# A change to a kernel

A Trainium2 kernel in Tile for eight cores. Each change is traced through the code before it is run; then its result is given, and at the end why.

## The inputs

From the reference program:

~~~python
D_MODEL = 1024
BATCH = 1
SEQ = 512
DEPTH = 2
GRID_W = 64
CTX_LEN = 256
Q_BLOCK = 128
ROPE_THETA = 10000.0
EPS = 1e-6
N_MOD = 6
N_BRANCH = 3
CONV_DIM = 512
CONV_WIDTH = 31
MLA_HEADS = 8
MLA_Q_RANK = 384
MLA_KV_RANK = 256
MLA_NOPE = 64
MLA_ROPE = 32
MLA_V = 64
MLA_QK = MLA_NOPE + MLA_ROPE
GQA_HEADS = 8
GQA_KV_HEADS = 2
GQA_HEAD_DIM = 64
GQA_GROUP = GQA_HEADS // GQA_KV_HEADS
D_FF = 2816
FFN_CONV_WIDTH = 3
MLA_SCALE = MLA_QK ** -0.5
GQA_SCALE = GQA_HEAD_DIM ** -0.5
SECTION_WIDTHS = (2 * CONV_DIM, MLA_Q_RANK, MLA_KV_RANK, MLA_ROPE,
                  GQA_HEADS * GQA_HEAD_DIM, GQA_KV_HEADS * GQA_HEAD_DIM, GQA_KV_HEADS * GQA_HEAD_DIM,
                  N_BRANCH * D_MODEL)
IN_COLS = 2 * CONV_DIM + MLA_Q_RANK + MLA_KV_RANK + MLA_ROPE + (GQA_HEADS + 2 * GQA_KV_HEADS) * GQA_HEAD_DIM + N_BRANCH * D_MODEL
kernel_name = 'hybrid_conv_mla_gqa_dit_trunk'
~~~

The reference program's inputs, by name, type and shape, before any split over the cores:

~~~text
x: bfloat16 [1, 512, 1024]
c: bfloat16 [1, 1024]
ctx: bfloat16 [1, 256, 1024]
c_ctx: bfloat16 [1024]
w_mod: bfloat16 [2, 1024, 6144]
b_mod: bfloat16 [2, 6144]
g_norm1: bfloat16 [2, 1024]
g_norm2: bfloat16 [2, 1024]
w_in: bfloat16 [2, 1024, 5536]
b_gate: bfloat16 [2, 3072]
conv_dw_w: bfloat16 [2, 31, 512]
conv_dw_b: bfloat16 [2, 512]
conv_ln_g: bfloat16 [2, 512]
conv_ln_b: bfloat16 [2, 512]
w_conv_out: bfloat16 [2, 512, 1024]
g_q_a: bfloat16 [2, 384]
w_q_b: bfloat16 [2, 384, 768]
g_kv_a: bfloat16 [2, 256]
w_kv_b: bfloat16 [2, 256, 1024]
g_mla_q: bfloat16 [2, 96]
g_mla_k: bfloat16 [2, 96]
w_mla_o: bfloat16 [2, 512, 1024]
g_gqa_q: bfloat16 [2, 64]
g_gqa_k: bfloat16 [2, 64]
w_gqa_o: bfloat16 [2, 512, 1024]
w_out: bfloat16 [2, 1024, 1024]
w_up: bfloat16 [2, 1024, 5632]
ffn_dw_w: bfloat16 [2, 3, 5632]
ffn_dw_b: bfloat16 [2, 5632]
w_down: bfloat16 [2, 2816, 1024]
~~~

## The kernel

This version passes the check below. Parts that the changes do not touch are left out, as marked.

~~~python
import ml_dtypes
import numpy as np
import concourse.bass as bass
from concourse import mybir
AF = mybir.ActivationFunctionType
ALU = mybir.AluOpType
AX = mybir.AxisListType
BF = mybir.dt.bfloat16
F32 = mybir.dt.float32
F16 = mybir.dt.float16
FR = mybir.dt.float32r
EIGHT = ("core_a", "core_b", "hbm")
EPS = 1e-6
FB = (128, 128, 96)
# ... lines 15 to 31 left out
def build_consts():
# ... lines 33 to 35 left out
    sel[64:128, 1] = 1.0
    rows = np.repeat(np.arange(8), 64).astype(np.float32)
    cols = np.tile(np.arange(64), 8).astype(np.float32)
    own = np.zeros((8, 96, 192), np.float32)
    own[:, :32, 0:32] = 1.0
    own[:, :32, 64:128] = 1.0
# ... lines 42 to 55 stand in the diff
        K(tc, ins, outs, es).run()
class K:
    def __init__(self, tc, ins, outs, es):
        self.tc, self.nc, self.ins, self.outs = tc, tc.nc, ins, outs
        self.const = es.enter_context(tc.sbuf_pool(name="const", bufs=1))
        self.wp = es.enter_context(tc.sbuf_pool(name="wts", bufs=1))
        self.ex = es.enter_context(tc.sbuf_pool(name="exch", bufs=1))
        self.wk = es.enter_context(tc.sbuf_pool(name="work", bufs=1))
        self.wk2 = es.enter_context(tc.sbuf_pool(name="work2", bufs=2))
# ... lines 65 to 72 stand in the diff
        self.view = {}
    def big(self, dtype=F32):
        return self.pb.tile([128, 512], F32, name="big", tag="big")
    def small(self, dtype=F32, cols=512):
        return self.pb.tile([128, cols], dtype, name="sml", tag="big")
    def dst(self, name, shape, dtype=F16):
        if name not in self.dsts:
            self.dsts[name] = self.ex.tile(shape, dtype, name=name)
        return self.dsts[name]
    def gather(self, out, in_, pat, rearr=False, sizes=None):
        cc = self.cc
        sem = cc.sems[self.nsem]
        self.nsem += 1
        kw = {"rearrange": pat, "sizes": sizes} if rearr else {"repeat": pat}
        inc = cc.remote_dma_broadcast_einops(out, in_, remote_sem=sem, **kw)
        cc.wait_inc(sem, inc, acquire=[out])
    def rsq(self, out, ssq, scale, n, P=128):
        nc = self.nc
        v = self.wk2.tile([128, 32], F32, name="rsqv")
        nc.vector.tensor_scalar(v[0:P, 0:n], ssq, scale, EPS, ALU.mult, ALU.add)
        nc.gpsimd.tensor_tensor(out, v[0:P, 0:n], self.nhalf[0:P, 0:n], ALU.pow)
    def setup(self):
        nc, ins, const = self.nc, self.ins, self.const
# ... lines 96 to 100 left out
        self.ident = self.c1[:, 0:128]
# ... lines 102 to 104 left out
        self.identh = const.tile([128, 128], F16, name="identh")
# ... lines 106 to 110 left out
        self.nhalf = const.tile([128, 32], F32, name="nhalf")
# ... lines 112 to 114 left out
        self.ones = const.tile([128, 1], BF, name="ones")
# ... lines 116 to 122 left out
        xin = self.wk.tile([128, 6, 128], BF, name="xin")
# ... lines 124 to 129 left out
        pt = self.small(BF, 1024)
# ... lines 131 to 133 left out
        th = const.tile([128, 16], F32, name="thc")
        nc.scalar.activation(th[:], self.p1[:, 0:16], AF.Tanh, scale=0.5)
        sc = const.tile([128, 16], F32, name="scf")
        nc.vector.scalar_tensor_tensor(sc[:], th[:], 1.0, self.p1[:, 0:16], ALU.add, ALU.mult)
        self.sc = const.tile([128, 8, 2, 2], BF, name="sc")
        scv = sc[:].rearrange("p (s k) -> p k s", s=2)
# ... lines 140 to 153 stand in the diff
    def load_wmod(self, l, between=lambda: None):
        nc, ins = self.nc, self.ins
        w = self.wp.tile([128, 8, 768], BF, name="w_mod", tag="modup")
        if l:
            self.hold(w)
        src = ins["w_mod"][l].rearrange("(k p) c -> p k c", p=128)
        for k in range(0, 8, 2):
            nc.sync.dma_start(out=w[:, k:k + 2, :], in_=src[:, k:k + 2, :])
            between()
        self.wmod[l] = w
# ... lines 164 to 168 left out
    def param_loads(self):
        nc, ins, const, pid = self.nc, self.ins, self.const, self.pid
# ... lines 171 to 176 left out
        self.own = const.tile([96, 192], F32, name="own")
        yield
        ld(out=self.own[:], in_=self.do[bass.ds(pid, 1), :, :].rearrange("a p c -> (a p) c"))
        for nm, c0, w in (("g_mla_q", 0, 96), ("g_mla_k", 96, 96), ("g_gqa_q", 192, 64), ("g_gqa_k", 256, 64)):
# ... lines 181 to 186 left out
        for i, nm in enumerate(("conv_dw_b", "conv_ln_g", "conv_ln_b")):
# ... lines 188 to 194 left out
        nc, const = self.nc, self.const
        pt = self.small(BF, 1024)
# ... lines 197 to 204 left out
        on = const.tile([1, 96], BF, name="onerow")
# ... lines 206 to 211 left out
        nc, const = self.nc, self.const
        for br, P in (("m", 97), ("g", 65)):
# ... lines 214 to 217 left out
        for S in (self.C, self.X):
# ... lines 219 to 221 left out
    def P(self, l, nm, i=0, half=False, P=128):
        c = {"bg": 3 * l + i, "dwb": 6 + l, "lng": 8 + l, "lnb": 10 + l, "qa": 12 + 3 * l + i, "kva": 18 + 2 * l + i,
             "fw": 22 + i + 6 * l, "fb": 58 + i + 2 * l}[nm]
        t = self.p2h if half else self.p2
        return t[0:P, c:c + 1]
    def mods(self, l):
        nc = self.nc
        w = self.wmod[l]
        ps = self.small()
        for k in range(8):
            for b in range(6):
                nc.tensor.matmul(ps[:, 4 * b:4 * b + 4], w[:, k, 128 * b:128 * b + 128], self.sc[:, k].rearrange("p a s -> p (a s)"), start=(k == 0 and b == 0), stop=(k == 7 and b == 5))
        pay = self.wk.tile([128, 6, 2], F32, name="modpay")
        bm = self.p1[:, 16 + 6 * l:22 + 6 * l]
        pv = ps[:, 0:24].rearrange("p (b a s) -> p b a s", a=2, s=2)
        nc.vector.tensor_tensor(pay[:], pv[:, :, 0, :], bm.unsqueeze(2).to_broadcast([128, 6, 2]), ALU.add)
        nc.vector.tensor_tensor(pay[:], pv[:, :, 1, :], pay[:], ALU.add)
        allm = self.dst(f"modall{l}", [128, 8, 12], F32)
        self.gather(allm[:], pay[:].rearrange("p b s -> p (b s)"), "R p f -> S p R f")
        if not hasattr(self, "vpid"):
            self.vpid = nc.vector.partition_id()
        m = self.const.tile([128, 6, 2], F32, name=f"mod{l}")
        view = allm[:].rearrange("p r f -> p (r f)").rearrange("p (j r s) -> p j r s", r=8, s=2)
        nc.vector.tensor_copy(m[:].unsqueeze(2), view[:, :, bass.ds(self.vpid, 1), :])
        A = self.const.tile([128, 2, 2], F32, name=f"modA{l}")
        for i, (j, g) in enumerate(((1, 28), (4, 30))):
            nc.vector.tensor_scalar(A[:, i, :], m[:, j, :], 1.0, self.p1[:, g + l:g + l + 1], ALU.add, ALU.mult)
        g1h = self.const.tile([128, 2], F32, name=f"g1h{l}")
        nc.vector.tensor_scalar(g1h[:], m[:, 2, :], 0.5, None, ALU.mult)
        self.mod[l] = m, A, g1h
# ... lines 252 to 259 left out
        nc, ins = self.nc, self.ins
# ... lines 261 to 273 left out
        glu = self.wtile("w_glu", [128, 8, 128], hold)
# ... lines 275 to 277 left out
        nc, ins, pid = self.nc, self.ins, self.pid
        g = self.wtile("w_gate", [128, 8, 384])
# ... lines 280 to 284 left out
        wo = self.wtile("w_o", [128, 8, 128])
        nc.sync.dma_start(out=wo[0:64], in_=ins["w_mla_o"][l].rearrange("(k p) c -> p k c", p=64))
        nc.sync.dma_start(out=wo[64:128], in_=ins["w_gqa_o"][l].rearrange("(k p) c -> p k c", p=64))
        wout = self.wtile("w_out", [128, 8, 128])
        nc.sync.dma_start(out=wout[:], in_=ins["w_out"][l].rearrange("(k p) c -> p k c", p=128))
    def weights_d(self, l):
        nc, ins, pid = self.nc, self.ins, self.pid
        up = self.wtile("w_up", [128, 8, 2, 352], True, "modup")
        src = ins["w_up"][l].rearrange("(k p) c -> p k c", p=128)
        for k in range(0, 8, 4):
            for h in range(2):
                nc.sync.dma_start(out=up[:, k:k + 4, h, :], in_=src[:, k:k + 4, bass.ds(pid * 352 + 2816 * h, 352)])
        dn = self.wtile("w_dn", [128, 3, 1024])
        for i in range(3):
            nc.sync.dma_start(out=dn[0:FB[i], i, :], in_=ins["w_down"][l, 128 * i:128 * i + FB[i], :])
    def diags(self, l):
        diag = self.W["diag"] = self.wp.tile([128, 16, 64], BF, name="diag")
        for q in range(2):
            self.nc.vector.tensor_tensor(
# ... lines 304 to 353 stand in the diff
        for nm, g0, nope, rot, c0 in (("mq", 0, 64, 32, 0), ("mk", 96, 64, 32, 0), ("gq", 192, 0, 64, 64), ("gk", 256, 0, 64, 64)):
            d = nope + rot
            g = self.gb[:, l, g0:g0 + d]
            C = self.wk.tile([96, d], F32, name="tc" + nm)
            if nope:
                nc.gpsimd.tensor_copy(C[:, 0:nope], g[:, 0:nope])
            nc.gpsimd.tensor_tensor(C[:, nope:d], g[:, nope:d], self.own[:, c0:c0 + rot], ALU.mult)
            Sn = self.wk.tile([96, rot], F32, name="ts" + nm)
            sv = Sn[:].rearrange("p (a h f) -> p a h f", a=2, h=2)
            ov = self.own[:, c0 + rot:c0 + 2 * rot].rearrange("p (a h f) -> p a h f", a=2, h=2)
# ... lines 364 to 367 left out
    def rope(self, out, src, nm, nh, nope, tab=None):
        nc = self.nc
        C, Sn = tab or self.tab[nm]
        d = C.shape[1]
        rot = d - nope
# ... lines 373 to 376 left out
        sv = Sn[:].rearrange("p (a h f) -> p a h f", a=2, h=2)
# ... lines 378 to 381 left out
    def qkv(self, l):
        nc, W = self.nc, self.W
        ht = self.dsts["ht"]
        w = W["w_lat"]
        T = 96
# ... lines 387 to 393 left out
        rs = self.wk.tile([T, 32], F32, name="rs")
        ep = self.wk.tile([T, 32], F32, name="ep")
        new = lambda nm, dt=F32, w=512: self.wkf.tile([T, w], dt, name=nm, tag="wf")
# ... lines 397 to 399 left out
        def bc(ap, h, d):
# ... lines 401 to 405 left out
        sq = new("sqk")
# ... lines 407 to 409 left out
        sq = new("sqa")
# ... lines 411 to 415 left out
        kr = self.wk.tile([T, 32], F32, name="krt")
        Ck, Sk = self.tab["mk"]
        self.rope(kr[:].unsqueeze(1), pkva[0:T, 256:288].unsqueeze(1), None, 1, 0, (Ck[:, 64:96], Sk))
        pgk = sec(1184, 256)
        vp = self.wk.tile([T, 8, 64], F16, name="vpay", tag="vpay", bufs=2)
        nc.scalar.copy(vp[:].rearrange("p (a g) c -> p a g c", a=2), pgk[0:T, 128:256].rearrange("p (a c) -> p a c", a=2).unsqueeze(2).to_broadcast([T, 2, 4, 64]))
# ... lines 422 to 428 stand in the diff
        sq = new("sqg")
        nc.scalar.activation(sq[:, 0:512], pgq[0:T, 0:512], AF.Square, scale=0.125)
        pt = self.big()
        for j in range(5):
            nc.tensor.transpose(pt[:, T * j:T * j + T], la[:, 128 * j:128 * j + 128], self.identf[0:T, 0:T])
        l32 = self.wk.tile([128, 5, T], F32, name="l32")
        lh = self.wk.tile([128, 2, 5, T], F16, name="lath")
        for c0, a, e in ((12 + 3 * l, 0, 3), (18 + 2 * l, 3, 5)):
# ... lines 437 to 463 left out
        sqs = []
        for b in range(2):
            s_ = heads(new("sqmk")[:, 0:256], 64)
            nc.scalar.activation(s_, pk[b][:, :, 0:64], AF.Square, scale=96 ** -0.5)
            sqs.append((12 + 4 * b, s_))
        vp = self.wk.tile([T, 8, 64], F16, name="vpay", tag="vpay", bufs=2)
        for b in range(2):
            nc.scalar.copy(vp[:, 4 * b:4 * b + 4, :], pk[b][:, :, 64:128])
        self.gather(self.dsts["vm"][:, :, 0:64], vp[:], "R (b p) S c -> S (R p) b c", True, dict(p=16))
# ... lines 473 to 479 stand in the diff
        nc.scalar.copy(gp[:, :, 1, :].rearrange("p (a g) c -> p a g c", a=2), ps[0:64, 0:2 * T].rearrange("p (a c) -> p a c", a=2).unsqueeze(2).to_broadcast([64, 2, 4, T]))
        for b in range(2):
            ps = self.big()
            for h in range(4):
                tr(trq, 4 * b + h, 64, ps, h)
            nc.scalar.copy(gp[:, 4 * b:4 * b + 4, 0, :], ps[0:64, 0:4 * T].rearrange("p (h c) -> p h c", h=4))
# ... lines 486 to 504 left out
        for b in range(2):
            o = heads(new("trmk", FR)[:, 0:384], 96)
            r = rs[:, 12 + 4 * b:16 + 4 * b]
            nc.vector.tensor_tensor(o[:, :, 0:64], tk[b], bc(r, 4, 64), ALU.mult)
            nc.vector.tensor_tensor(o[:, :, 64:96], kr[:].unsqueeze(1).to_broadcast([T, 4, 32]), bc(r, 4, 32), ALU.mult)
            trm2.append(o)
        for b in range(2):
            o = heads(new("trmq", FR)[:, 0:384], 96)
# ... lines 513 to 519 stand in the diff
                for h in range(4):
                    tr(src[b], h, 96, ps, h)
                dst, sv = mp[:, 4 * b:4 * b + 4, i, :], ps[0:96, 0:4 * T].rearrange("p (h c) -> p h c", h=4)
                if b:
                    nc.vector.tensor_copy(dst, sv)
                else:
                    nc.scalar.copy(dst, sv)
# ... lines 527 to 580 stand in the diff
        nc.vector.scalar_tensor_tensor(y[0:64, 15:15 + n], th[:, 0:n], 1.0, ps[0:64, 0:n], ALU.add, ALU.mult)
        nc.vector.tensor_copy(y[64:128, 14:14 + n], y[0:64, 15:15 + n])
    def conv_taps(self, l, S):
        nc, W = self.nc, self.W
        n, nh = S.n, S.nh
        y = self.y2[S.name]
# ... lines 587 to 590 left out
        yb = self.wk.tile([128, nh], F16, name="yb" + S.name)
        sq = self.wk2.tile([128, 256], BF, name="ysq")
        nc.scalar.activation(yb[:], pc[:, 0:nh], AF.Identity, bias=self.P(l, "dwb"))
        nc.scalar.activation(sq[:, 0:nh], pc[:, 0:nh], AF.Square, bias=self.P(l, "dwb"))
        st = self.small()
# ... lines 596 to 600 left out
        pay = self.wk.tile([128, 2 * S.nb], F32, name="lnpay" + S.name)
        nc.vector.tensor_copy(pay[:], st[:, 0:2 * S.nb])
        sa = self.dst("ln" + S.name, [128, 8, 2 * S.nb], F32)
        self.gather(sa[:], pay[:], "R p f -> S p R f")
        return yb
    def conv_b(self, l, S, yb):
        nc = self.nc
        n, nh, nb = S.n, S.nh, S.nb
        hb = nh // 128
# ... lines 610 to 627 stand in the diff
                for b in range(hb):
                    c = i * nb + 2 * b + hf
                    nc.tensor.matmul(bc[64 * hf:64 * hf + 64, i * nh + 128 * b:i * nh + 128 * b + 128], rb[:, c:c + 1].to_broadcast([128, 64]), self.identh, start=True, stop=True)
        t = self.wkf.tile([128, 512], F32, name="lnt", tag="wf")
        nc.vector.tensor_tensor(t[:, 0:nh], yb[:], bc[:, 0:nh], ALU.mult)
# ... lines 633 to 635 left out
        th = self.wkf.tile([128, 512], F32, name="lnth", tag="wf")
        nc.scalar.activation(th[:, 0:nh], v[:, 0:nh], AF.Tanh)
        ypay = self.wk.tile([128, nh], F16, name="ypay" + S.name)
        nc.vector.scalar_tensor_tensor(ypay[:], th[:, 0:nh], 1.0, v[:, 0:nh], ALU.add, ALU.mult)
        ya = self.dst("y" + S.name, [128, 8, nh])
# ... lines 641 to 652 stand in the diff
        n, nh = S.n, S.nh
        ya = self.dsts["y" + S.name]
        pc = [self.big(), self.big()]
        for k in range(8):
            for hf in range(2):
                sl = slice(64 * hf, 64 * hf + 64)
                nc.tensor.matmul(pc[hf][:, 0:nh], W["w_co"][sl, k, :], ya[sl, k, :], start=(k == 0), stop=(k == 7))
        u = self.wk.tile([128, n], F16, name="mu0" + S.name)
        for hf in range(2):
            nc.vector.scalar_tensor_tensor(u[:, nh * hf:nh * hf + nh], T[:, 0, nh * hf:nh * hf + nh], 1.0, pc[hf][:, 0:nh], ALU.add, ALU.mult)
# ... lines 663 to 861 stand in the diff
~~~

## The check

Each version is built for the chip and then run in the instruction-level simulator with its race detector on. The run must end, and the outputs must be finite and agree with the reference within bounds. A version can fail by a data race, a semaphore race, a deadlock, NaN or inf, wrong values, a read of memory that it has not written, or a refusal by the build. The simulator fills memory that was never written with NaN and refuses most reads of bytes that still belong to an earlier tile. Tile gives a tile its slot at its first write; tiles of one tag take their slots in the order in which the code first writes them, while other ready work may be reordered; a deadlock over slots is found when the kernel is built.

## Change 1, to the kernel above

~~~diff
--- before.py
+++ after.py
@@ -42,14 +42,19 @@
     for rot, c0 in ((32, 0), (64, 64)):
         c, s = (a.T for a in rope_tables(rot, rows, cols))
         s = s.reshape(512, 2, 2, rot // 4) * np.array([-1.0, 1.0], np.float32)[None, None, :, None]
-        own[:, 32:, c0:c0 + rot] = c.reshape(8, 64, rot)
-        own[:, 32:, c0 + rot:c0 + 2 * rot] = s.reshape(8, 64, rot)
+        for h in range(2):
+            own[:, 32 + 32 * h:64 + 32 * h, c0:c0 + rot] = c.reshape(2, 8, 32, rot)[h]
+            own[:, 32 + 32 * h:64 + 32 * h, c0 + rot:c0 + 2 * rot] = s.reshape(2, 8, 32, rot)[h]
     return (np.concatenate([eye, sel], 1).astype(ml_dtypes.bfloat16), eye, own)
 class Stream:
-    def __init__(self, name, n, nt, cond):
-        self.name, self.n, self.nt, self.cond = name, n, nt, cond
-        self.nb = n // 128
-        self.nh = n // 2
+    def __init__(self, i):
+        self.i, self.name = i, "cab"[i]
+        self.cond = 1 if i == 0 else 0
+        self.sl = slice(256 * i, 256 * i + 256)
+class Wide:
+    def __init__(self, name, a, e):
+        self.name, self.n, self.sl = name, e - a, slice(a, e)
+        self.nb, self.nh = self.n // 128, self.n // 2
 def kernel(tc, ins, outs):
     from contextlib import ExitStack
     with ExitStack() as es:
@@ -65,8 +70,8 @@
         self.wkb = es.enter_context(tc.sbuf_pool(name="workb", bufs=14))
         self.wkf = es.enter_context(tc.sbuf_pool(name="workf", bufs=8))
         self.pb = es.enter_context(tc.psum_pool(name="pbig", bufs=8))
-        self.C = Stream("c", 256, 32, 1)
-        self.X = Stream("x", 512, 64, 0)
+        self.S = [Stream(i) for i in range(3)]
+        self.C, self.X = Wide("c", 0, 256), Wide("x", 256, 768)
         self.es = es
         self.nsem = 0
         self.dsts = {}
@@ -140,14 +145,13 @@
         nc.vector.tensor_scalar(scv, scv, 0.5, None, ALU.mult)
         nc.vector.tensor_copy(self.sc[:, :, 0, :], scv)
         nc.vector.tensor_tensor(self.sc[:, :, 1, :], scv, self.sc[:, :, 0, :], ALU.subtract)
-        self.xT = {}
-        for S, b0 in ((self.C, 0), (self.X, 2)):
-            px = self.small(BF, 1024)
-            for b in range(S.nb):
-                nc.tensor.transpose(px[:, b * 128:b * 128 + 128], xin[:, b0 + b, :], self.ident)
-            xt = const.tile([128, S.n], F32, name="xT" + S.name)
-            nc.vector.tensor_copy(xt[:], px[:, 0:S.n])
-            self.xT[S.name] = xt
+        self.xT = const.tile([128, 768], F32, name="xT")
+        px = self.small(BF, 1024)
+        for b in range(6):
+            nc.tensor.transpose(px[:, b * 128:b * 128 + 128], xin[:, b, :], self.ident)
+        nc.vector.tensor_copy(self.xT[:], px[:, 0:768])
+        self.negid = const.tile([128, 128], BF, name="negid")
+        nc.gpsimd.tensor_scalar(self.negid[:], self.ident, -1.0, None, ALU.mult)
     def some_params(self, k):
         for _ in range(k):
             next(self.plg, None)
@@ -304,50 +308,79 @@
                 diag[64 * q:64 * q + 64],
                 self.ident[64 * q:64 * q + 64, 64 * q:64 * q + 64].unsqueeze(1).to_broadcast([64, 16, 64]),
                 self.p2h[64 * q:64 * q + 64, 80 + 16 * l:96 + 16 * l].unsqueeze(2).to_broadcast([64, 16, 64]), ALU.mult)
-    def norm_stats(self, S):
-        nc = self.nc
-        xt = self.xT[S.name]
+    def rstd(self, out, ssq, scale, n):
+        g = self.nc.gpsimd
+        v = self.wk2.tile([128, 2, 8], F32, name="rsv")
+        g.tensor_scalar(v[:, 0, 0:n], ssq, scale, EPS, ALU.mult, ALU.add)
+        g.tensor_tensor(v[:, 1, 0:n], v[:, 0, 0:n], self.nhalf[:, 0:n], ALU.pow)
+        g.tensor_copy(out[:, 0, 0:n], v[:, 1, 0:n])
+        g.tensor_tensor(out[:, 1, 0:n], v[:, 1, 0:n], out[:, 0, 0:n], ALU.subtract)
+    def square(self, sl, eng):
         sq = self.wkb.tile([128, 512], BF, name="sq", tag="wb")
-        nc.scalar.activation(sq[:, 0:S.n], xt[:], AF.Square)
+        n = sl.stop - sl.start
+        xs = self.xT[:, sl]
+        if eng == "act":
+            self.nc.scalar.activation(sq[:, 0:n], xs, AF.Square)
+        else:
+            self.nc.vector.tensor_tensor(sq[:, 0:n], xs, xs, ALU.mult)
+        return sq
+    def stats(self, name, sqs):
+        nc = self.nc
+        nb = sum(b for _, b in sqs)
         ps = self.small()
-        for b in range(S.nb):
-            nc.tensor.matmul(ps[:, b:b + 1], sq[:, 128 * b:128 * b + 128], self.ones[:], start=True, stop=True)
-        pay = self.wk.tile([128, S.nb], F32, name="stpay" + S.name)
-        nc.vector.tensor_copy(pay[:], ps[:, 0:S.nb])
-        st = self.dst("st" + S.name, [128, 8, S.nb], F32)
-        self.gather(st[:], pay[:], "R p f -> S p R f")
-    def bcast(self, ps, rb, n, P=128, M=128):
-        for b in range(n):
-            self.nc.tensor.matmul(ps[0:M, 128 * b:128 * b + 128], rb[:, b:b + 1].to_broadcast([128, M]), self.ident, start=True, stop=True)
-    def norm_apply(self, l, S, which):
-        nc = self.nc
-        xt = self.xT[S.name]
-        st = self.dsts["st" + S.name]
-        ssq = self.wk2.tile([128, 4], F32, name="ssq")
-        nc.vector.tensor_reduce(ssq[:, 0:S.nb], st[:].rearrange("p r b -> p b r"), AX.X, ALU.add)
-        r = self.wk2.tile([128, 4], F32, name="rbf")
-        self.rsq(r[:, 0:S.nb], ssq[:, 0:S.nb], 1.0 / 1024, S.nb)
-        rb = self.wk2.tile([128, 2, 4], BF, name="rbn")
-        nc.vector.tensor_copy(rb[:, 0, 0:S.nb], r[:, 0:S.nb])
-        nc.vector.tensor_tensor(rb[:, 1, 0:S.nb], r[:, 0:S.nb], rb[:, 0, 0:S.nb], ALU.subtract)
-        bc = self.big()
-        for b in range(S.nb):
-            for i in range(2):
-                nc.tensor.matmul(bc[:, 128 * b:128 * b + 128], rb[:, i, b:b + 1].to_broadcast([128, 128]), self.ident, start=(i == 0), stop=(i == 1))
+        c = 0
+        for sq, k in sqs:
+            for b in range(k):
+                nc.tensor.matmul(ps[:, c:c + 1], sq[:, 128 * b:128 * b + 128], self.ones[:], start=True, stop=True)
+                c += 1
+        pay = self.wk2.tile([128, 8], F32, name="stpay")
+        nc.vector.tensor_copy(pay[:, 0:nb], ps[:, 0:nb])
+        self.gather(self.dsts[name][:], pay[:, 0:nb], "R p f -> S p R f")
+    def norm_bc(self, name, nb):
+        nc = self.nc
+        ssq = self.wk2.tile([128, 8], F32, name="ssq")
+        nc.vector.tensor_reduce(ssq[:, 0:nb], self.dsts[name][:].rearrange("p r b -> p b r"), AX.X, ALU.add)
+        rb = self.wk2.tile([128, 2, 8], BF, name="rbn")
+        self.rstd(rb, ssq[:, 0:nb], 1.0 / 1024, nb)
+        bcs = []
+        for b0 in range(0, nb, 4):
+            bc = self.big()
+            for b in range(b0, min(nb, b0 + 4)):
+                for i in range(2):
+                    nc.tensor.matmul(bc[:, 128 * (b - b0):128 * (b - b0) + 128], rb[:, i, b:b + 1].to_broadcast([128, 128]), self.ident, start=(i == 0), stop=(i == 1))
+            bcs.append(bc)
+        return bcs
+    def norm1(self, l):
+        nc = self.nc
+        bcs = self.norm_bc("st", 6)
+        m, A, _ = self.mod[l]
+        for W, bc, parts in ((self.C, 0, ((0, 0),)), (self.X, 1, ((0, 1), (256, 2)))):
+            cond = 1 if W is self.C else 0
+            n = W.n
+            t = self.wkf.tile([128, 512], F32, name="nt", tag="wf")
+            for a in range(W.sl.start, W.sl.stop, 256):
+                o = a - W.sl.start
+                bp = bcs[a // 512][:, a % 512:a % 512 + 256]
+                nc.vector.scalar_tensor_tensor(t[:, o:o + 256], self.xT[:, a:a + 256], A[:, 0, cond:cond + 1], bp, ALU.mult, ALU.mult)
+            bias = m[:, 0, cond:cond + 1]
+            for o, i in parts:
+                hv = self.hpay[:, :, :, 32 * i:32 * i + 32]
+                tv = t[:, o:o + 256].rearrange("p (s c) -> p s c", s=8)
+                nc.scalar.activation(hv[:, :, 0, :], tv, AF.Identity, bias=bias)
+                nc.vector.scalar_tensor_tensor(hv[:, :, 1, :], tv, bias, hv[:, :, 0, :], ALU.add, ALU.subtract)
+        self.gather(self.dsts["ht"][:], self.hpay[:], "R p S i c -> S p R i c", True)
+        e1 = self.dsts["e1"]
+        for i in range(l, 3):
+            self.gather(e1[:, :, 256 * i:256 * i + 256], self.hpay[:, :, 0, 32 * i:32 * i + 32], "R p a c -> S p R (a c)")
+    def norm2(self, l, S):
+        nc = self.nc
+        (bc,) = self.norm_bc("st" + S.name, 2)
         t = self.wkf.tile([128, 512], F32, name="nt", tag="wf")
         m, A, _ = self.mod[l]
-        nc.vector.scalar_tensor_tensor(t[:, 0:S.n], xt[:], A[:, which, S.cond:S.cond + 1], bc[:, 0:S.n], ALU.mult, ALU.mult)
-        bias = m[:, 3 * which, S.cond:S.cond + 1]
-        if which:
-            h = self.wk.tile([128, S.n], F16, name="hown" + S.name)
-            nc.scalar.activation(h[:], t[:, 0:S.n], AF.Identity, bias=bias)
-            return h[:]
-        o = 0 if S.cond else 32
-        hv = self.hpay[:, :, :, o:o + S.nt]
-        tv = t[:, 0:S.n].rearrange("p (s c) -> p s c", s=8)
-        nc.scalar.activation(hv[:, :, 0, :], tv, AF.Identity, bias=bias)
-        nc.vector.scalar_tensor_tensor(hv[:, :, 1, :], tv, bias, hv[:, :, 0, :], ALU.add, ALU.subtract)
-        return hv[:, :, 0, :]
+        nc.vector.scalar_tensor_tensor(t[:, 0:256], self.xT[:, S.sl], A[:, 1, S.cond:S.cond + 1], bc[:, 0:256], ALU.mult, ALU.mult)
+        h = self.wk.tile([128, 256], F16, name="hown" + S.name)
+        nc.scalar.activation(h[:], t[:, 0:256], AF.Identity, bias=m[:, 3, S.cond:S.cond + 1])
+        self.gather(self.dsts["e2"][:, :, S.sl], h[:], "R p c -> S p R c")
     def rope_gains(self, l):
         nc = self.nc
         self.tab = {}
@@ -422,7 +455,7 @@
         sq = new("sqg")
         nc.scalar.activation(sq[:, 0:128], pgk[0:T, 0:128], AF.Square, scale=0.125)
         nc.vector.tensor_reduce(ms[:, 28:30], heads(sq[:, 0:128], 64), AX.X, ALU.add)
-        self.gather(self.dsts["vg"][:, :, 64:128], vp[:], "R (b p) S c -> S (R p) b c", True, dict(p=16))
+        self.gather(self.dsts["vg"][:, :, 0:64], vp[:], "R (b p) S c -> S (R p) b c", True, dict(p=16))
         tk = self.wk.tile([T, 2, 64], F32, name="tgk")
         self.rope(tk[:], heads(pgk[0:T, 0:128], 64), "gk", 2, 0)
         pgq = sec(672, 512)
@@ -473,7 +506,7 @@
         for c, s_ in sqs:
             nc.vector.tensor_reduce(ms[:, c:c + 4], s_, AX.X, ALU.add)
         yield "up"
-        gp = self.wk.tile([64, 8, 2, T], FR, name="gpay", tag="rsc")
+        gp = self.wk.tile([64, 8, 2, T], FR, name="gpay", tag="xp", bufs=2)
         ps = self.big()
         for h in range(2):
             tr(trk, h, 64, ps, h)
@@ -513,7 +546,7 @@
             nc.vector.tensor_tensor(o, tm[b], bc(rs[:, 4 + 4 * b:8 + 4 * b], 4, 96), ALU.mult)
             trm.append(o)
         yield "mla"
-        mp = self.wk.tile([96, 8, 2, T], FR, name="mlapay", tag="rsx")
+        mp = self.wk.tile([96, 8, 2, T], FR, name="mlapay", tag="xp", bufs=2)
         for i, src in ((1, trm2), (0, trm)):
             for b in range(2):
                 ps = self.big()
@@ -527,54 +560,72 @@
         self.gather(self.dsts["qkm"][0:96], mp[:], "R d S s (b p) -> S d s (b R p)", True, dict(p=16))
     def att_max(self, S, br):
         nc = self.nc
-        n, nb = S.n, S.nb
         P = 96 if br == "m" else 64
         qk = self.dsts["qk" + br]
-        q0 = 0 if S.cond else 256
-        mx = self.wk2.tile([128, 4, 2], F32, name="mx")
+        q0 = S.sl.start
         parts = ((0, 256),) if S.cond else ((0, 384), (384, 768))
-        for b in range(nb):
+        mx = self.wk2.tile([128, 2, 2], F32, name="mx")
+        nm = self.wk2.tile([128, 2], BF, name="nm")
+        for b in range(2):
             for j, (a, e) in enumerate(parts):
                 ps = self.big()
                 nc.tensor.matmul(ps[:, 0:e - a], qk[0:P, 0, q0 + 128 * b:q0 + 128 * b + 128], qk[0:P, 1, a:e], start=True, stop=True)
-                nc.vector.reduce_max(mx[:, b, j:j + 1], ps[:, 0:e - a], axis=AX.X)
-        nm = self.wk2.tile([128, 4], BF, name="nm")
-        if len(parts) == 2:
-            nc.vector.tensor_tensor(mx[:, 0:nb, 0], mx[:, 0:nb, 0], mx[:, 0:nb, 1], ALU.max)
-        nc.vector.tensor_scalar(nm[:, 0:nb], mx[:, 0:nb, 0], -1.0, None, ALU.mult)
+                nc.vector.reduce_max(nm[:, b:b + 1] if S.cond else mx[:, b, j:j + 1], ps[:, 0:e - a], axis=AX.X)
+        if not S.cond:
+            nc.vector.tensor_reduce(nm[:], mx[:], AX.X, ALU.max)
+        return nm
+    def att_row(self, S, br, nm):
+        nc = self.nc
+        P = 96 if br == "m" else 64
         pm = self.small()
-        for b in range(nb):
-            nc.tensor.matmul(pm[P:P + 1, 128 * b:128 * b + 128], nm[:, b:b + 1], self.ident, start=True, stop=True, tile_position=(0, P))
-        nc.scalar.copy(qk[P:P + 1, 0, q0:q0 + n], pm[P:P + 1, 0:n])
-    def att_main(self, S, br, opay):
-        nc = self.nc
-        n = S.n
+        for b in range(2):
+            nc.tensor.matmul(pm[P:P + 1, 128 * b:128 * b + 128], nm[:, b:b + 1], self.negid[:], start=True, stop=True, tile_position=(0, P))
+        nc.scalar.copy(self.dsts["qk" + br][P:P + 1, 0, S.sl], pm[P:P + 1, 0:256])
+    def att_main(self, S, br):
+        nc = self.nc
         scale = 96 ** -0.5 if br == "m" else 64 ** -0.5
         qk, va = self.dsts["qk" + br], self.dsts["v" + br]
-        q0, nk = (0, 256) if S.cond else (256, 768)
-        q = qk[:, 0, q0:q0 + n]
+        nch = 2 if S.cond else 6
         po = self.big()
-        nch = nk // 128
+        pts = []
+        def pv(b):
+            for q in range(2):
+                nc.tensor.matmul(po[:, 65 * q:65 * q + 65], pts[b][:, 128 * q:128 * q + 128], va[:, b, 0:65], start=(b == 0 and q == 0), stop=(b == nch - 1 and q == 1))
         for b in range(nch):
             ps = self.big()
-            nc.tensor.matmul(ps[:, 0:n], qk[:, 1, 128 * b:128 * b + 128], q, start=True, stop=True)
+            nc.tensor.matmul(ps[:, 0:256], qk[:, 1, 128 * b:128 * b + 128], qk[:, 0, S.sl], start=True, stop=True)
             p = self.wkb.tile([128, 512], BF, name="p", tag="wb")
-            nc.scalar.activation(p[:, 0:n], ps[:, 0:n], AF.Exp, scale=scale)
-            nc.tensor.matmul(po[:, 0:n], va[:, b, :], p[:, 0:n], start=(b == 0), stop=(b == nch - 1))
-        o0, s0 = (0, 64) if br == "m" else (64, 0)
-        rc = self.wkf.tile([128, 512], F32, name="rc", tag="wf")
-        nc.vector.reciprocal(rc[o0:o0 + 64, 0:n], po[s0:s0 + 64, 0:n])
-        perm = lambda ap: ap.rearrange("p (b r t) -> p b r t", r=8, t=16)
-        nc.vector.tensor_tensor(opay[o0:o0 + 64, :].rearrange("p (r b t) -> p b r t", r=8, t=16),
-                                perm(po[o0:o0 + 64, 0:n]), perm(rc[o0:o0 + 64, 0:n]), ALU.mult)
+            nc.scalar.activation(p[:, 0:256], ps[:, 0:256], AF.Exp, scale=scale)
+            pts.append(p)
+            if b >= 2:
+                pv(b - 2)
+        for b in range(max(0, nch - 2), nch):
+            pv(b)
+        return po
+    def att_norm(self, po):
+        nc = self.nc
+        ov = po[:, 0:130].rearrange("p (q d) -> p q d", d=65)
+        rc = self.wk2.tile([128, 2, 1], F32, name="rc")
+        nc.vector.reciprocal(rc[:], ov[:, :, 64:65])
+        o = self.wk2.tile([128, 2, 64], F16, name="onorm", bufs=3)
+        nc.vector.tensor_tensor(o[:], ov[:, :, 0:64], rc[:].to_broadcast([128, 2, 64]), ALU.mult)
+        return o
+    def att_out(self, S, br, o, opay):
+        nc = self.nc
+        o0 = 0 if br == "m" else 64
+        pt = self.small(F16, 1024)
+        for q in range(2):
+            nc.tensor.transpose(pt[o0:o0 + 64, 128 * q:128 * q + 128], o[:, q, :], self.identh[:])
+        nc.scalar.copy(opay[o0:o0 + 64, :].rearrange("p (r b t) -> p b r t", r=8, t=16),
+                       pt[o0:o0 + 64, 0:256].rearrange("p (b r t) -> p b r t", r=8, t=16))
     def proj(self, ps, w, c0, M, h, n):
         for k in range(8):
             self.nc.tensor.matmul(ps[0:M, 0:n], w[:, k, c0:c0 + M], h[:, k, :], start=(k == 0), stop=(k == 7))
-    def conv_glu(self, l, S, h):
+    def conv_glu(self, l, S):
         nc, W = self.nc, self.W
         n, nh = S.n, S.nh
         ps = self.big()
-        self.proj(ps, W["w_glu"], 0, 128, h, n)
+        self.proj(ps, W["w_glu"], 0, 128, self.dsts["e1"][:, :, S.sl], n)
         th = self.wkb.tile([64, 512], F16, name="gth", tag="wb")
         nc.scalar.activation(th[:, 0:n], ps[64:128, 0:n], AF.Tanh, scale=0.5)
         y = self.y2[S.name]
@@ -610,18 +661,18 @@
         sa = self.dsts["ln" + S.name]
         s = self.wk2.tile([128, 8], F32, name="lns")
         nc.vector.tensor_reduce(s[:, 0:2 * nb], sa[:].rearrange("p r b -> p b r"), AX.X, ALU.add)
-        mu = self.wk2.tile([128, 4], F32, name="lnmu")
-        nc.vector.tensor_scalar(mu[:, 0:nb], s[:, 0:nb], -1.0 / 512, None, ALU.mult)
-        mq = self.wk2.tile([128, 4], F32, name="lnmq")
-        nc.vector.tensor_tensor(mq[:, 0:nb], mu[:, 0:nb], mu[:, 0:nb], ALU.mult)
-        va = self.wk2.tile([128, 4], F32, name="lnva")
-        nc.vector.scalar_tensor_tensor(va[:, 0:nb], s[:, nb:2 * nb], 1.0 / 512, mq[:, 0:nb], ALU.mult, ALU.subtract)
-        nc.vector.tensor_scalar(va[:, 0:nb], va[:, 0:nb], 0.0, None, ALU.max)
-        r = self.wk2.tile([128, 4], F32, name="lnr")
-        self.rsq(r[:, 0:nb], va[:, 0:nb], 1.0, nb)
+        g = nc.gpsimd
+        v = self.wk2.tile([128, 4, 4], F32, name="lnv4")
+        mu, mq, va, r = (v[:, k, 0:nb] for k in range(4))
+        g.tensor_scalar(mu, s[:, 0:nb], -1.0 / 512, None, ALU.mult)
+        g.tensor_tensor(mq, mu, mu, ALU.mult)
+        g.tensor_scalar(va, s[:, nb:2 * nb], 1.0 / 512, None, ALU.mult)
+        g.tensor_tensor(va, va, mq, ALU.subtract)
+        g.tensor_scalar(va, va, 0.0, EPS, ALU.max, ALU.add)
+        g.tensor_tensor(r, va, self.nhalf[:, 0:nb], ALU.pow)
         rb = self.wk2.tile([128, 8], F16, name="lnrb")
-        nc.vector.tensor_copy(rb[:, 0:nb], r[:, 0:nb])
-        nc.vector.tensor_tensor(rb[:, nb:2 * nb], r[:, 0:nb], mu[:, 0:nb], ALU.mult)
+        g.tensor_copy(rb[:, 0:nb], r)
+        g.tensor_tensor(rb[:, nb:2 * nb], r, mu, ALU.mult)
         bc = self.big()
         for i in range(2):
             for hf in range(2):
@@ -641,12 +692,12 @@
         self.gather(ya[:], ypay[:], "R p c -> S p R c")
     def gate_tile(self, S):
         return self.wk.tile([128, 3, S.n], F16, name="gate" + S.name, tag="gate" + S.name)
-    def gates(self, l, S, h, T, blocks=(0, 1, 2)):
+    def gates(self, l, S, T, blocks=(0, 1, 2)):
         nc = self.nc
         n = S.n
         for b in blocks:
             ps = self.big()
-            self.proj(ps, self.W["w_gate"], 128 * b, 128, h, n)
+            self.proj(ps, self.W["w_gate"], 128 * b, 128, self.dsts["e1"][:, :, S.sl], n)
             nc.scalar.activation(T[:, b, :], ps[:, 0:n], AF.Tanh, scale=0.5, bias=self.P(l, "bg", b, True))
     def merge_a(self, l, S, T):
         nc, W = self.nc, self.W
@@ -663,199 +714,216 @@
         return u
     def merge(self, l, S, T, u0):
         nc, W = self.nc, self.W
-        n = S.n
-        oa = self.view["o" + S.name]
-        u = [u0] + [self.wkb.tile([128, 512], F16, name=f"mu{i}", tag="wb") for i in range(2)]
+        oa = self.dsts["e2"]
+        u = [self.wkb.tile([128, 512], F16, name=f"mu{i}", tag="wb") for i in range(2)]
         po = [self.big(), self.big()]
         for k in range(8):
             for i in range(2):
                 sl = slice(64 * i, 64 * i + 64)
-                nc.tensor.matmul(po[i][:, 0:n], W["w_o"][sl, k, :], oa[sl, k, :], start=(k == 0), stop=(k == 7))
+                nc.tensor.matmul(po[i][:, 0:256], W["w_o"][sl, k, :], oa[sl, k, S.sl], start=(k == 0), stop=(k == 7))
         for i in range(2):
-            nc.vector.scalar_tensor_tensor(u[1 + i][:, 0:n], T[:, 1 + i, :], 1.0, po[i][:, 0:n], ALU.add, ALU.mult)
-        nc.vector.tensor_tensor(u[1][:, 0:n], u[1][:, 0:n], u[2][:, 0:n], ALU.add)
-        mp = self.wk.tile([128, n], F16, name="mpay" + S.name)
-        nc.vector.tensor_tensor(mp[:], u[0][:, 0:n], u[1][:, 0:n], ALU.add)
-        self.gather(self.view["m" + S.name], mp[:], "R p c -> S p R c")
+            nc.vector.scalar_tensor_tensor(u[i][:, 0:256], T[:, 1 + i, :], 1.0, po[i][:, 0:256], ALU.add, ALU.mult)
+        nc.vector.tensor_tensor(u[0][:, 0:256], u[0][:, 0:256], u0, ALU.add)
+        mp = self.wk2.tile([128, 256], F16, name="mpay")
+        nc.vector.tensor_tensor(mp[:], u[0][:, 0:256], u[1][:, 0:256], ALU.add)
+        self.gather(self.dsts["e1"][:, :, S.sl], mp[:], "R p c -> S p R c")
     def outproj(self, l, S):
         nc = self.nc
-        n = S.n
         ps = self.big()
-        self.proj(ps, self.W["w_out"], 0, 128, self.view["m" + S.name], n)
-        xt = self.xT[S.name]
-        nc.vector.scalar_tensor_tensor(xt[:], ps[:, 0:n], self.mod[l][2][:, S.cond:S.cond + 1], xt[:], ALU.mult, ALU.add)
-    def ffn(self, l, S, h):
-        nc, W = self.nc, self.W
-        n = S.n
-        up, dn = W["w_up"], W["w_dn"]
-        F = self.wk.tile([128, 3, n], F16, name="F" + S.name, tag="gate" + S.name)
+        self.proj(ps, self.W["w_out"], 0, 128, self.dsts["e1"][:, :, S.sl], 256)
+        xt = self.xT[:, S.sl]
+        nc.vector.scalar_tensor_tensor(xt, ps[:, 0:256], self.mod[l][2][:, S.cond:S.cond + 1], xt, ALU.mult, ALU.add)
+    def ffn_up(self, l, S):
+        nc, up = self.nc, self.W["w_up"]
+        h = self.dsts["e2"]
+        a, e = {0: (0, 256), 1: (256, 513), 2: (511, 768)}[S.i]
+        n, o = e - a, S.sl.start - a
+        F = self.wk2.tile([128, 3, 256], F16, name="F")
         for i, M in enumerate(FB):
             cs = []
-            for hf in range(2):
+            for hf in (1, 0):
                 half = hf == 1
                 ps = self.big()
                 for k in range(8):
-                    nc.tensor.matmul(ps[0:M, 0:n], up[:, k, hf, 128 * i:128 * i + M], h[:, k, :], start=(k == 0), stop=(k == 7))
+                    nc.tensor.matmul(ps[0:M, 0:n], up[:, k, hf, 128 * i:128 * i + M], h[:, k, a:e], start=(k == 0), stop=(k == 7))
                 w = [self.P(l, "fw", 12 * i + 2 * t + hf, half, M) for t in range(3)]
                 c = self.wkf.tile([128, 512], F32, name=f"cv{hf}", tag="wf")
-                nc.scalar.activation(c[0:M, 0:n], ps[0:M, 0:n], AF.Identity, scale=w[1], bias=self.P(l, "fb", 4 * i + hf, half, M))
-                nc.vector.scalar_tensor_tensor(c[0:M, 1:n], ps[0:M, 0:n - 1], w[0], c[0:M, 1:n], ALU.mult, ALU.add)
-                nc.vector.scalar_tensor_tensor(c[0:M, 0:n - 1], ps[0:M, 1:n], w[2], c[0:M, 0:n - 1], ALU.mult, ALU.add)
+                nc.scalar.activation(c[0:M, 0:256], ps[0:M, o:o + 256], AF.Identity, scale=w[1], bias=self.P(l, "fb", 4 * i + hf, half, M))
+                lo = 1 - o
+                nc.vector.scalar_tensor_tensor(c[0:M, lo:256], ps[0:M, lo + o - 1:o + 255], w[0], c[0:M, lo:256], ALU.mult, ALU.add)
+                hi = min(256, n - o - 1)
+                nc.vector.scalar_tensor_tensor(c[0:M, 0:hi], ps[0:M, o + 1:o + 1 + hi], w[2], c[0:M, 0:hi], ALU.mult, ALU.add)
                 cs.append(c)
-            th = self.wkb.tile([128, 512], F16, name="fth", tag="wb")
-            nc.scalar.activation(th[0:M, 0:n], cs[1][0:M, 0:n], AF.Tanh)
-            nc.vector.scalar_tensor_tensor(cs[1][0:M, 0:n], th[0:M, 0:n], 1.0, cs[1][0:M, 0:n], ALU.add, ALU.mult)
-            nc.vector.tensor_tensor(F[0:M, i, :], cs[0][0:M, 0:n], cs[1][0:M, 0:n], ALU.mult)
-        rp = self.wk.tile([128, 8, n], F16, name="rspay" + S.name, tag="rs" + S.name)
-        for j in range(8):
+                if half:
+                    th = self.wkb.tile([128, 512], F16, name="fth", tag="wb")
+                    nc.scalar.activation(th[0:M, 0:256], c[0:M, 0:256], AF.Tanh)
+            nc.vector.scalar_tensor_tensor(cs[0][0:M, 0:256], th[0:M, 0:256], 1.0, cs[0][0:M, 0:256], ALU.add, ALU.mult)
+            nc.vector.tensor_tensor(F[0:M, i, :], cs[0][0:M, 0:256], cs[1][0:M, 0:256], ALU.mult)
+        return F
+    def ffn_down(self, l, S, F):
+        nc, dn = self.nc, self.W["w_dn"]
+        rp = self.wk.tile([128, 8, 256], F16, name="rspay", tag="xp", bufs=2)
+        for j in range(0, 8, 2):
             ps = self.big()
-            for i, M in enumerate(FB):
-                nc.tensor.matmul(ps[:, 0:n], dn[0:M, i, 128 * j:128 * j + 128], F[0:M, i, :], start=(i == 0), stop=(i == 2))
-            if j % 2:
-                nc.vector.tensor_copy(rp[:, j, :], ps[:, 0:n])
+            for jj in range(2):
+                for i, M in enumerate(FB):
+                    nc.tensor.matmul(ps[:, 256 * jj:256 * jj + 256], dn[0:M, i, 128 * (j + jj):128 * (j + jj) + 128], F[0:M, i, :], start=(i == 0), stop=(i == 2))
+            sv = ps[:].rearrange("p (j c) -> p j c", j=2)
+            if j % 4:
+                nc.vector.tensor_copy(rp[:, j:j + 2, :], sv)
             else:
-                nc.scalar.copy(rp[:, j, :], ps[:, 0:n])
-        self.gather(self.view["rs" + S.name], rp[:], "R p S c -> S p R c", True)
+                nc.scalar.copy(rp[:, j:j + 2, :], sv)
+        self.gather(self.dsts["e1"][:, :, S.sl], rp[:], "R p S c -> S p R c", True)
     def ffn_res(self, l, S):
         nc = self.nc
-        n = S.n
-        ra = self.view["rs" + S.name]
+        ra = self.dsts["e1"]
         ps = self.big()
         for k in range(8):
-            nc.tensor.matmul(ps[:, 0:n], self.identh[:], ra[:, k, :], start=(k == 0), stop=(k == 7))
-        xt = self.xT[S.name]
-        nc.vector.scalar_tensor_tensor(xt[:], ps[:, 0:n], self.mod[l][0][:, 5, S.cond:S.cond + 1], xt[:], ALU.mult, ALU.add)
+            nc.tensor.matmul(ps[:, 0:256], self.identh[:], ra[:, k, S.sl], start=(k == 0), stop=(k == 7))
+        xt = self.xT[:, S.sl]
+        nc.vector.scalar_tensor_tensor(xt, ps[:, 0:256], self.mod[l][0][:, 5, S.cond:S.cond + 1], xt, ALU.mult, ALU.add)
     def declare(self):
-        C, X = self.C, self.X
         for l in range(2):
             self.dst(f"modall{l}", [128, 8, 12], F32)
         self.dst("ht", [128, 8, 2, 96])
         self.dst("qkm", [97, 2, 768], FR)
         self.dst("qkg", [65, 2, 768], FR)
-        self.dst("vm", [128, 6, 128])
-        self.dst("vg", [128, 6, 128])
+        self.dst("vm", [128, 6, 66])
+        self.dst("vg", [128, 6, 66])
+        self.dst("e1", [128, 8, 768])
+        self.dst("e2", [128, 8, 768])
+        self.dst("st", [128, 8, 6], F32)
+        for S in self.S:
+            self.dst("st" + S.name, [128, 8, 2], F32)
+        for W in (self.C, self.X):
+            self.dst("ln" + W.name, [128, 8, 2 * W.nb], F32)
+            self.dst("y" + W.name, [128, 8, W.nh])
         self.hpay = self.wk.tile([128, 8, 2, 96], F16, name="hpay")
         self.mod = {}
-        for S in (C, X):
-            self.dst("st" + S.name, [128, 8, S.nb], F32)
-            e1, e2 = (self.dst(f"e{i}" + S.name, [128, 8, S.n]) for i in range(2))
-            self.view["h1" + S.name] = self.view["rs" + S.name] = e1[:]
-            self.view["o" + S.name] = self.view["h2" + S.name] = e2[:]
-            self.view["m" + S.name] = e1[:]
-            self.dst("ln" + S.name, [128, 8, 2 * S.nb], F32)
-            self.dst("y" + S.name, [128, 8, S.nh])
     def run(self):
         tc, nc = self.tc, self.nc
         self.declare()
-        with tc.collective(replica_groups=[list(range(8))], shared_outs=[t[:] for t in self.dsts.values()], sems=47) as cc:
+        with tc.collective(replica_groups=[list(range(8))], shared_outs=[t[:] for t in self.dsts.values()], sems=52) as cc:
             self.cc = cc
             ms = tc.manual_schedule()
             ms.__enter__()
             self.setup()
             for l in range(2):
                 self.layer(l)
-            X = self.X
-            xb = self.wk.tile([128, 512], BF, name="xb")
-            nc.vector.tensor_copy(xb[:], self.xT["x"][:])
-            pt = self.small(BF, 1024)
-            for b in range(4):
-                nc.tensor.transpose(pt[:, 128 * b:128 * b + 128], xb[:, 128 * b:128 * b + 128], self.ident)
-            op = self.wk.tile([128, 4, 128], BF, name="op")
-            nc.vector.tensor_copy(op[:], pt[:, 0:512].rearrange("p (b c) -> p b c", c=128))
-            oa = self.dst("oa", [128, 4, 1024], BF)[:] if False else self.view["o" + X.name].bitcast(BF).rearrange("p r c -> p (r c)").rearrange("p (b c) -> p b c", b=4)
-            self.gather(oa, op[:], "R p b c -> S p b (R c)")
+            flat = self.dsts["e2"].bitcast(BF)[:].rearrange("p r c -> p (r c)") if False else self.dsts["e2"][:].rearrange("p r c -> p (r c)").bitcast(BF)
+            oas = []
+            for S in self.S[1:]:
+                self.ffn_res(1, S)
+                xb = self.wkb.tile([128, 512], BF, name="xb", tag="wb")
+                nc.scalar.copy(xb[:, 0:256], self.xT[:, S.sl])
+                pt = self.small(BF, 1024)
+                for b in range(2):
+                    nc.tensor.transpose(pt[:, 128 * b:128 * b + 128], xb[:, 128 * b:128 * b + 128], self.ident)
+                op = self.wk2.tile([128, 2, 128], BF, name="op")
+                nc.vector.tensor_copy(op[:], pt[:, 0:256].rearrange("p (b c) -> p b c", c=128))
+                oa = flat[:, 2048 * (S.i - 1):2048 * S.i].rearrange("p (b c) -> p b c", b=2)
+                self.gather(oa, op[:], "R p b c -> S p b (R c)")
+                oas.append(oa)
             ms.__exit__(None, None, None)
-        nc.sync.dma_start(out=self.outs[0][0].rearrange("(b p) c -> p b c", p=128), in_=oa)
+        ov = self.outs[0][0].rearrange("(h b p) c -> h p b c", h=2, p=128)
+        for h, oa in enumerate(oas):
+            (nc.sync, nc.scalar)[h].dma_start(out=ov[h], in_=oa)
+    def until(self, gen, mark):
+        for m in gen:
+            if m == mark:
+                break
     def layer(self, l):
         C, X = self.C, self.X
-        SS = [C, X]
-        full = SS if l == 0 else [X]
-        for S in SS:
-            self.norm_stats(S)
+        SS = self.S[l:]
         if l == 0:
+            self.stats("st", [(self.square(slice(0, 512), "act"), 4), (self.square(slice(512, 768), "act"), 2)])
             self.W = {}
             self.mods(0)
             self.weights_a(0, False)
             self.weights_b(0, False)
             self.setup0()
-        H = {S.name: self.norm_apply(l, S, 0) for S in SS}
-        self.gather(self.dsts["ht"][:], self.hpay[:], "R p S i c -> S p R i c", True)
-        for S in full:
-            self.gather(self.view["h1" + S.name], H[S.name], "R p a c -> S p R (a c)")
+        self.norm1(l)
         self.weights_c(l)
         if l == 0:
+            self.load_wmod(1)
             self.setup2()
         self.rope_gains(l)
         self.diags(l)
-        h1 = {S.name: self.view["h1" + S.name] for S in full}
         q = self.qkv(l)
-        T = {S.name: self.gate_tile(S) for S in full}
-        yb = {}
+        T = {W.name: self.gate_tile(W) for W in ((C, X) if l == 0 else (X,))}
+        yb, u = {}, {}
         self.until(q, "lat")
         if l == 0:
-            self.conv_glu(l, C, h1["c"])
+            self.conv_glu(l, C)
             self.until(q, "up")
-            self.conv_glu(l, X, h1["x"])
+            self.conv_glu(l, X)
             yb["c"] = self.conv_taps(l, C)
             self.until(q, "gqa")
             yb["x"] = self.conv_taps(l, X)
             self.until(q, "mla")
-            self.gates(l, X, h1["x"], T["x"])
-            self.gates(l, C, h1["c"], T["c"])
+            self.gates(l, X, T["x"])
+            self.mods(1)
             self.until(q, None)
-            self.load_wmod(1)
         else:
-            self.gates(l, X, h1["x"], T["x"], (0,))
+            self.gates(l, X, T["x"], (0,))
             self.until(q, "up")
-            self.conv_glu(l, X, h1["x"])
+            self.conv_glu(l, X)
             self.until(q, "gqa")
             yb["x"] = self.conv_taps(l, X)
             self.until(q, "mla")
-            self.gates(l, X, h1["x"], T["x"], (1, 2))
+            self.gates(l, X, T["x"], (1, 2))
             self.until(q, None)
-        op = {S.name: self.wk.tile([128, S.n], F16, name="opay" + S.name) for S in full}
-        u = {}
-        self.att_max(X, "g")
+        self.weights_d(l)
+        op = {S.i: self.wk.tile([128, 256], F16, name="opay" + S.name) for S in SS}
+        nm = {}
+        for S in SS:
+            nm[S.i] = self.att_max(S, "g")
         if l == 0:
+            self.gates(l, C, T["c"])
             self.conv_b(l, C, yb["c"])
-            self.att_max(C, "g")
-        self.att_main(X, "g", op["x"])
+        for S in SS:
+            self.att_row(S, "g", nm[S.i])
+        po, on = {}, {}
+        for S in SS:
+            po[S.i] = self.att_main(S, "g")
         self.conv_b(l, X, yb["x"])
+        for S in SS:
+            nm[S.i] = self.att_max(S, "m")
+            on[S.i] = self.att_norm(po[S.i])
+            self.att_out(S, "g", on[S.i], op[S.i])
+        for S in SS:
+            self.att_row(S, "m", nm[S.i])
         if l == 0:
-            self.att_max(C, "m")
-            self.att_main(C, "g", op["c"])
-        self.att_max(X, "m")
-        if l == 0:
-            self.att_main(C, "m", op["c"])
-            self.gather(self.view["oc"], op["c"][:], "R p c -> S p R c")
-            self.mods(1)
             u["c"] = self.merge_a(l, C, T["c"])
-        self.att_main(X, "m", op["x"])
-        self.gather(self.view["ox"], op["x"][:], "R p c -> S p R c")
-        if l == 0:
-            self.merge(l, C, T["c"], u["c"])
+        for S in SS:
+            po[S.i] = self.att_main(S, "m")
+            o = self.att_norm(po[S.i])
+            self.att_out(S, "m", o, op[S.i])
+            self.gather(self.dsts["e2"][:, :, S.sl], op[S.i][:], "R p c -> S p R c")
         u["x"] = self.merge_a(l, X, T["x"])
-        self.weights_d(l)
-        if l == 0:
-            self.outproj(l, C)
-            self.norm_stats(C)
-        self.merge(l, X, T["x"], u["x"])
-        H = {}
-        if l == 0:
-            H["c"] = self.norm_apply(l, C, 1)
-            self.gather(self.view["h2c"], H["c"], "R p c -> S p R c")
-        self.outproj(l, X)
-        self.norm_stats(X)
-        H["x"] = self.norm_apply(l, X, 1)
-        self.gather(self.view["h2x"], H["x"], "R p c -> S p R c")
+        def loc(S):
+            W = C if S.cond else X
+            a = S.sl.start - W.sl.start
+            return T[W.name][:, :, a:a + 256], u[W.name][:, a:a + 256]
+        for S in SS:
+            self.merge(l, S, *loc(S))
+        for S in SS:
+            self.outproj(l, S)
+            self.stats("st" + S.name, [(self.square(S.sl, "act"), 2)])
+        for S in SS:
+            self.norm2(l, S)
         if l == 0:
             self.weights_a(1, True)
             self.weights_b(1, True)
-        for S in full:
-            self.ffn(l, S, self.view["h2" + S.name])
-        for S in full:
-            self.ffn_res(l, S)
-    def until(self, gen, mark):
-        for m in gen:
-            if m == mark:
-                break
+        F = {}
+        for k, S in enumerate(SS):
+            F[S.i] = self.ffn_up(l, S)
+            if k:
+                self.ffn_down(l, SS[k - 1], F[SS[k - 1].i])
+        self.ffn_down(l, SS[-1], F[SS[-1].i])
+        if l == 0:
+            sqs = []
+            for S in SS:
+                self.ffn_res(l, S)
+                sqs.append((self.square(S.sl, "act"), 2))
+            self.stats("st", sqs)
~~~

### Trace

1. Inventory of the hunks.
- Consts: `own` rows 32..95 become two halves of 32 tokens.
- `Stream(i)`/`Wide`: three 256-column streams, plus wide C and X.
- Setup: one `xT` [128,768], `negid`.
- Norms: `rstd`, `square`, `stats`, `norm_bc`, `norm1`, `norm2`; tags `rsv`, `stpay`, `ssq`, `rbn`; shared `st`, `stc`, `sta`, `stb`, `ht`, `e1`, `e2`.
- `qkv`: `vg` values move to 0:64; `gpay` and `mlapay` move to tag `xp`, bufs 2.
- Attention: split into `att_max`, `att_row`, `att_main`, `att_norm`, `att_out`; tags `mx`, `nm`, `rc`, `onorm`.
- `conv_b`: small arithmetic moves to GpSimd, tile `lnv4`.
- Merge, outproj, FFN: per stream, in `e1`/`e2`; tags `mpay`, `F`, `xp`.
- `declare`: new shapes; `run`: sems 47 to 52. `run`/`layer`: new order, output in two halves.

2. Token order. `hpay` columns 32i..32i+31 for core s hold tokens 256i+32s+c, from `rearrange("p (s c) -> p s c", s=8)`. `own` uses `c.reshape(2, 8, 32, rot)[h]`, so X token 256h+32r+j: equal. The qk gather puts token 32R+16b'+p at position 128b+16R+p, two blocks per stream. `att_out` maps `(b r t)` back to `(r b t)` with b=2: first token 0, middle r=3,b=1,t=5 is 117, last is 255. The order closes.

3. Norm statistics. `norm_bc("st", 6)` makes two banks, columns 0:512 and 512:768. `bcs[a // 512][:, a % 512:...]` reads bank 0 at 0 and 256, bank 1 at 0. Each column block is a start/stop pair issued in turn, so a finished block's cleared bits do no harm: the Trainium skill's PSUM page says that `first_mm` clears bits and not data.

4. P·V accumulation. `po` holds columns 0:65 and 65:130 in one bank, with start only at b=0,q=0. By the same PSUM page, q=1's first matmul finds its bits clear and overwrites; later trips add. `pv(b-2)` lags by two; for nch=6 the loop runs pv 0..3 and the tail 4,5; for nch=2 the tail runs 0,1. Each chunk is used once. The ones in column 64 of `vg` and `vm` are set in left-out lines; whether the `vg` fill reaches column 64 is not printed.

5. Max sign. `nm` now holds +max and `negid` is -I, so row P gets -max. The conditional stream reduces into bf16 `nm` directly; max adds nothing up, and whether a builder check objects is not printed. The bf16 rounding is shared by numerator and denominator.

6. FFN borders. S0: a=0,n=256,o=0; left tap c[1:256] from ps[0:255], right c[0:255] from ps[1:256]. S1: n=257,o=0; right c[0:256] from ps[1:257]. S2: a=511,o=1; left c[0:256] from ps[0:256], right c[0:255] from ps[2:257]. Lengths match and the middle border is crossed correctly.

7. Remote reuse of `e1`/`e2`. Can a core's `mp` land while a peer's gates read h1? `mp` needs the peers' `op`, sent after `att_main(S, "m")`, whose matmuls follow all gates on TensorE; the TensorE page has matmuls finish in program order. `rp` needs peers' h2, after their outproj. The final `oa` for S1 spans all columns of rows 0..2 of `e2`; it needs peers' `rp(1)`, and `ffn_down(1)` follows `ffn_up(2)` in the loop. Layer 1 h1 needs `st`, sent after all three `ffn_res`. These are ordered.

8. Semaphore count. Layer 0: st 1, mods 1, ht 1, e1 3, qkv 4, ln 2, y 2, mods(1) 1, op 3, merge 3, stats 3, h2 3, ffn 3, st 1 = 31. Layer 1: ht 1, e1 2, qkv 4, ln 1, y 1, then five groups of 2 = 19. Final 2. Total 52, as declared.

9. Slots of held tiles. `F`, bufs 2: F0, F1, down(0), F2: enough. `po`: three of eight banks held, five left. `xp`: 2 x 6144 bytes replaces 6144 + 8192. `pts`: six of 14.

10. `nm`: `self.wk2.tile([128, 2], BF, name="nm")` in a pool with bufs=2. Layer 0 runs `for S in SS: nm[S.i] = self.att_max(S, "g")` with three streams, and reads come only in the later `att_row` loop. Trip 0 writes nm0 in slot 0, trip 1 writes nm1 in slot 1. Trip 2's `nc.vector.tensor_reduce(nm[:], mx[:], AX.X, ALU.max)` needs slot 0, whose last reader is the TensorE matmul of `att_row(S0)`.

11. Can that matmul run first? In the written order TensorE has `gates(l, C)` and `conv_b(C)` ahead of it. `conv_b`'s broadcast matmul reads `lnrb`, computed from `s`, whose `nc.vector.tensor_reduce(s...)` stands behind nm2's write on VectorE. So VectorE waits for att_row(0), which waits for conv_b's matmul, which waits for VectorE. The cycle closes if the written order is kept.

12. Is it kept? The code runs under `tc.manual_schedule()`, which by its name keeps the written order. If ready work could still be moved, conv_b's reduce could pass nm2's write and the cycle would open; no data dependency forces it. The printed lines do not settle this.

13. The "m" round repeats it: three `att_max(S, "m")` before any `att_row(S, "m")`, with `att_norm(2)` on VectorE behind nm2's write and `att_out(2)` on TensorE ahead of att_row(0). Layer 1 has two streams and fits. `onorm` was given bufs=3 although it is used at once, while `nm` was left at two.

14. Remaining places. GpSimd operands in `rstd` and `conv_b` are all SBUF. The transpose into pt[64:128] starts at a legal partition. `load_wmod(1)` takes `modup` after mods(0), and `w_up` takes it after mods(1).

15. Weighing. Values, cross-core order and semaphores hold. The one structural fault is three live `nm` tiles in two slots, met in layer 0 while the kernel is built. The forecast is a slot deadlock, with doubt over whether the scheduler may reorder around it.

Verdict before the run: it deadlocks (chance of passing: 30 in 100).

### Result

The version deadlocked.

~~~text
concourse.bass_interp.DeadlockException: Deadlock detected!
Tile nm_916 (needed by I-929, InstTensorReduce from kernel.py::575) is waiting for a slot of tag 'nm' (without tag= or offset=, a tile's tag is its name) of pool 'work2' (bufs=2); all of that tag's slots are held by nm_893, nm_901.
If the tiles on a line above must be live at the same time, raise bufs= for their tag or give some of them another tag.
Core 0, ins I-961, InstTensorReduce from kernel.py::663 deadlocked waiting for instruction I-929, InstTensorReduce from kernel.py::575 to start in instruction I-961
Core 0, ins I-963, InstTensorScalarPtr from kernel.py::667 deadlocked waiting for instruction I-961, InstTensorReduce from kernel.py::663 to complete in instruction I-963
Core 0, ins I-964, InstTensorTensor from kernel.py::668 deadlocked waiting for instruction I-963, InstTensorScalarPtr from kernel.py::667 to complete in instruction I-964
Core 0, ins I-965, InstTensorScalarPtr from kernel.py::669 deadlocked waiting for instruction I-961, InstTensorReduce from kernel.py::663 to complete in instruction I-965
Core 0, ins I-965, InstTensorScalarPtr from kernel.py::669 deadlocked waiting for instruction I-964, InstTensorTensor from kernel.py::668 to start in instruction I-965
Core 0, ins I-966, InstTensorTensor from kernel.py::670 deadlocked waiting for instruction I-965, InstTensorScalarPtr from kernel.py::669 to complete in instruction I-966
Core 0, ins I-966, InstTensorTensor from kernel.py::670 deadlocked waiting for instruction I-964, InstTensorTensor from kernel.py::668 to complete in instruction I-966
Core 0, ins I-967, InstTensorScalarPtr from kernel.py::671 deadlocked waiting for instruction I-966, InstTensorTensor from kernel.py::670 to complete in instruction I-967
Core 0, ins I-968, InstTensorTensor from kernel.py::672 deadlocked waiting for instruction I-967, InstTensorScalarPtr from kernel.py::671 to complete in instruction I-968
Core 0, ins I-970, InstTensorCopy from concourse/kernels
~~~

## Trying a fix

Steps 10, 11 and 13 found it: nm_893 and nm_901 hold both slots of tag 'nm', so I-929, the third stream's reduce, cannot start, and conv_b's reduce I-961 queues behind it. The message is cut after I-970. Three slots must be supplied.

~~~diff
--- before.py
+++ after.py
@@ -566,5 +566,5 @@
         parts = ((0, 256),) if S.cond else ((0, 384), (384, 768))
         mx = self.wk2.tile([128, 2, 2], F32, name="mx")
-        nm = self.wk2.tile([128, 2], BF, name="nm")
+        nm = self.wk2.tile([128, 2], BF, name="nm", bufs=3)
         for b in range(2):
             for j, (a, e) in enumerate(parts):
~~~

The most `nm` tiles live at once is three, and all three of the "g" round are read by `att_row` before the "m" round writes any, so three slots close the cycle in both rounds. The added space is one tiny slot. A later fault may have been hidden, since no values or races were examined before the deadlock: the left-out fill of `vg`, or the reuse of `e1` and `e2` across cores. The trace found both likely sound. Chance of passing: 77 in 100.

The patched version passed the check.

The patched version passed, not run on a chip: the wait for a third `nm` slot is gone, and no later fault shows. `bufs=3` cures the fault and gives up one small slot more, with no overlap or part of the change lost. The "m" round uses the same line. "The trace found both likely sound" is false for the fill of `vg`: step 4 left it open, as it rests on left-out lines. "Three slots close the cycle" should say that they open it. "Three slots must be supplied" is too strict: reading each `nm` before the third is written, as the old `att_max` did, also needs only two.

## Why change 1 failed

The deciding rule comes from the check's description and the message: a tile gets its slot at its first write, and three live tiles do not fit in bufs=2. That alone is a wait; it is a deadlock because the `att_row` matmul that frees a slot stands on TensorE behind `conv_b`'s matmul, whose input needs the VectorE reduce queued behind the third `nm`. The old kernel had the same two slots, but its `att_max` contained the row matmul, so at most one `nm` waited for its reader when the next was written.

On a chip. The build stops while the instructions are being ordered, so no program exists and nothing reaches a chip.

The trace in hindsight. The verdict was right. Steps 10 and 11 decided it, and the message confirms their VectorE link: I-961 waits for I-929 "to start". It also bears out the written order there, which step 12 left open after a guess from the name `manual_schedule`.

Step 7 is false in "spans all columns of rows 0..2": 2048 = 2 x 768 + 512, so row 2 is covered only to column 511. Its ordering argument stands.

Step 13's second round was not reached in the failing version; the patched version has three slots there too, because it is the same line.

Steps 4 and 5 left doubts about the ones column and the bf16 `reduce_max`; the patched version settles both for this check. Step 8's four `qkv` gathers rest partly on left-out lines.

To carry over. When a helper is split so that a loop over streams makes all its tiles before a later loop reads them, count the tiles live at once against the tag's bufs, and check whether their releasing reader stands behind work that needs the blocked engine.
